# A change to a kernel

A Trainium2 kernel in raw Bass. Each change is traced through the code before it is run; then its result is given, and at the end why.

## The inputs

From the reference program:

~~~python
D_MODEL = 1024
BATCH = 1
SEQ = 512
DEPTH = 1
HEAD_DIM = 64
ROPE_DIMS = HEAD_DIM // 4
ROPE_THETA = 500000.0
NORM_EPS = 1e-6
NEG_INF = -1e30
NSA_HEADS = 8
NSA_KV_GROUPS = 2
NSA_Q_PER_KV = NSA_HEADS // NSA_KV_GROUPS
CMP_BLOCK = 32
CMP_STRIDE = 16
CMP_HIDDEN = 256
SLC_BLOCK = 64
SLC_TOPN = 16
FORCE_SCORE = 1e3
WIN = 512
NSA_QBLOCK = 64
DIL_PATTERNS = ((128, 1), (512, 4), (2048, 16))
DIL_GROUPS = len(DIL_PATTERNS)
DIL_HEADS_PER_GROUP = 4
DIL_WIDTH = DIL_HEADS_PER_GROUP * HEAD_DIM
DIL_BLOCK = 128
NSA_Q_COLS = NSA_HEADS * HEAD_DIM
NSA_KV_COLS = NSA_KV_GROUPS * HEAD_DIM
NSA_GATE_COLS = 3 * NSA_HEADS
DIL_COLS = DIL_GROUPS * 3 * DIL_WIDTH
MERGE_COLS = 2 * D_MODEL
IN_COLS = NSA_Q_COLS + 6 * NSA_KV_COLS + NSA_GATE_COLS + DIL_COLS + MERGE_COLS
PEER_HEADS = 8
PEER_NKEYS = 128
PEER_TOPK = 16
PEER_QDIM = 128
PEER_N_EXPERTS = PEER_NKEYS ** 2
PEER_CHUNK = 128
DEPTH_2 = 2
POOL_WIDTH = 512
POOL_WINDOWS = (2, 4, 8, 16)
GLA_HEADS = 4
GLA_DK = 64
def setup_inputs(seed=0):
    out = dict(first_inputs(seed))
    for name, value in second_inputs(seed + 1).items():
        if name != "x":
            out[name + "_2"] = value
    return out
def setup_inputs(seed=0):
    import zlib
    import numpy as np
    out = dict(_drawn_inputs(seed))
    spreads = {}
    factors = {'nsa_q_norm': 3.524,
     'nsa_k_norm': 4.257,
     'dil_q_norm': 3.908,
     'dil_k_norm': 4.141,
     'norm_post_ffn_2': 3.421,
     'pool_scale_2': 9.674,
     'gla_norm_2': 15.795,
     'mla_q_norm_2': 8.0,
     'mla_kv_norm_2': 8.0}
    for name, (base, spread) in spreads.items():
        noise = np.random.default_rng([zlib.crc32(name.encode()), seed]).standard_normal(out[name].shape)
        drawn = base * np.exp(spread * noise) if base else spread * noise
        out[name] = __import__('jax').numpy.asarray(drawn.astype(out[name].dtype))
    for name, factor in factors.items():
        out[name] = (out[name] * factor).astype(out[name].dtype)
    return out
~~~

## The kernel

This version passes the check below. Parts that the changes do not touch are left out, as marked.

~~~python
from contextlib import ExitStack, contextmanager
import numpy as np
import concourse.bass as bass
from concourse import mybir
F32 = mybir.dt.float32
F32R = mybir.dt.float32r
I32 = mybir.dt.int32
BF16 = mybir.dt.bfloat16
U32 = mybir.dt.uint32
ACT = mybir.ActivationFunctionType
ALU = mybir.AluOpType
AX_X = mybir.AxisListType.X
P = 128
# ... lines 14 to 16 left out
DC = D // P
HD = 64
# ... lines 19 to 40 left out
N_TILES = 18
N_FIRST, G_AT = Z_CHUNKS + 1, N_TILES
# ... lines 43 to 57 left out
    def sem(self, name):
        self.sems.append(self.nc.alloc_semaphore(f"{self.name}_{name}"))
        return self.sems[-1]
    def sb(self, name, shape, dt=F32, side=None):
        return self.stack.enter_context(self.nc.sbuf_tensor(f"{self.name}_{name}", shape, dt, side=side))
# ... lines 63 to 78 left out
    def sb(self, name, shape, dt=F32):
        return self.stacks[-1].enter_context(self.nc.sbuf_tensor(name, shape, dt))
class Steps:
    def __init__(self, eng, sem):
        self.eng, self.sem, self.base, self.n = eng, sem, 0, 0
# ... lines 84 to 101 left out
    scores_at, turned, mixed = banks
# ... lines 103 to 107 left out
        bias = [st.sb(f"bias{j}", [P, n_p]) for j in range(2)]
# ... lines 109 to 111 left out
        (zeroed, scored, max_done, exp_done, scaled, turn_done, copied_v, copied_s, mix_done, stored, dve_steps) = (
            st.sem(x) for x in ("zeroed", "scored", "max_done", "exp_done", "scaled", "turn_done", "copied_v",
                                "copied_s", "mix_done", "stored", "dve_steps"))
# ... lines 115 to 117 left out
            def _(sp):
                beside.sync(sp)
# ... lines 120 to 247 left out
def paired_attention(nc, name, C, pairs, scale, cols, ps, beside, by_scalar):
    N, SIDES, WIDE, RING = len(pairs), 2, 4 * P, 3
    K, extra = len(pairs[0].parts), int(pairs[0].extra is not None)
    chunks = [extra + -(-len(p.values) // 2) for p in pairs]
    before = [sum(chunks[:n]) for n in range(N + 1)]
    scores = ps[:, 0:2048].rearrange("p (u c) -> p u c", u=SIDES)
    mixed, turned = ps[:, 2048:2048 + P], [ps[:, at] for at in (slice(2560, 3072), slice(3072, 3584))]
    with Stage(nc, name) as st:
        probs = [st.sb(f"probs{j}", [P, SIDES, cols]) for j in range(2)]
        probs_t = [st.sb(f"probs_t{j}", [P, WIDE]) for j in range(RING)]
        top, bias, den, rden, wgt = ([st.sb(f"{x}{j}", [P, SIDES, K]) for j in range(2)]
                                     for x in ("top", "bias", "den", "rden", "wgt"))
        (scored, max_done, exp_done, inverted, weights_done, scaled, turn_done, copied_s, copied_v, chunk_mixed, stored, dve_steps) = (
            st.sem(x) for x in ("scored", "max_done", "exp_done", "inverted", "weights_done", "scaled", "turn_done", "copied_s",
                                "copied_v", "chunk_mixed", "stored", "dve_steps"))
# ... lines 263 to 274 left out
        with nc.Block() as block:
            @block.sync
            def _(sp):
                beside.sync(sp)
            @block.gpsimd
            def _(pool):
                beside.gpsimd(pool)
            @block.tensor
            def _(pe):
# ... lines 284 to 294 left out
                def turn(n, c):
# ... lines 296 to 298 left out
                    if c < extra:
                        of = pairs[n].extra[0]
# ... lines 301 to 308 left out
                def mix(n, c):
                    g = before[n] + c
                    pe.wait_ge(*copied_after(g))
                    if c == 0 and n >= 1:
                        pe.wait_ge(stored, n)
# ... lines 314 to 316 left out
                    else:
                        blocks = blocks_of(n, c)
                        for j, (_, v) in enumerate(blocks):
                            for u in range(SIDES):
                                rows, at = slice(64 * u, 64 * u + 64), (u * len(blocks) + j) * P
                                mm = nc.tensor.matmul(mixed[rows, :], v[:, rows], probs_t[g % RING][:, at:at + P],
# ... lines 323 to 329 stand in the diff
                    beside.tensor(pe, n)
                    for c in range(chunks[n]):
                        if c == extra:
                            pe.wait_ge(scaled, SIDES * (n + 1))
                        turn(n, c)
# ... lines 335 to 341 stand in the diff
                steps = Steps(dve, dve_steps)
                def largest(n):
# ... lines 344 to 347 left out
                    for u in range(SIDES):
                        of = scores[:, u, :].rearrange("p (k c) -> p k c", k=K)[:, :, 0:width]
                        steps.after(V.tensor_reduce(top[n % 2][:, u, :], of, AX_X, ALU.max, negate=True))
                        V.tensor_scalar(bias[n % 2][:, u, :], top[n % 2][:, u, :], scale, None, ALU.mult).then_inc(max_done, 1)
# ... lines 352 to 385 left out
            def _(act):
                S = nc.scalar
                def exps(n):
                    if n >= 2:
                        act.wait_ge(turn_done, before[n - 1])
                    for u in range(SIDES):
                        act.wait_ge(max_done, SIDES * n + u + 1)
                        for k, (col, width) in enumerate(pairs[n].parts):
                            ins = S.activation(probs[n % 2][:, u, col:col + width], scores[:, u, col:col + width], ACT.Exp,
                                               bias=bias[n % 2][:, u, k:k + 1], scale=scale, accum_out=den[n % 2][:, u, k:k + 1])
# ... lines 396 to 419 left out
        self.nc, self.ident, self.z, self.k_both, self.masks, self.keep = nc, ident, z, k_both, masks, keep
        self.gates, self.scale, self.bank, self.to = gates, scale, bank, to
# ... lines 422 to 494 left out
        self.hi = [st.sb(f"hi{s}", [P, D], F32R, side="right") for s in range(self.RING)]
        self.lo = [st.sb(f"lo{s}", [P, D], F32R, side="right") for s in range(self.RING)]
# ... lines 497 to 506 left out
    def high(self, act, n):
        if n >= len(self.pieces):
            return
        w = self.width(n)
        act.wait_ge(self.arrived[n % self.RAW], 16 * (n // self.RAW + 1))
        if n >= self.RING:
            act.wait_ge(self.used, n - self.RING + 1)
        self.nc.scalar.activation(self.hi[n % self.RING][:, 0:w], self.raw[n % self.RAW][:, 0:w],
                                  ACT.Copy).then_inc(self.hi_done, 1)
    def low(self, dve, n):
        if n >= len(self.pieces):
            return
        w = self.width(n)
        dve.wait_ge(self.hi_done, n + 1)
        self.nc.vector.tensor_tensor(self.lo[n % self.RING][:, 0:w], self.raw[n % self.RAW][:, 0:w],
                                     self.hi[n % self.RING][:, 0:w].bitcast(F32), ALU.subtract).then_inc(self.lo_done, 1)
    def ready(self, pe, n):
        pe.wait_ge(self.lo_done, n + 1)
        return self.hi[n % self.RING], self.lo[n % self.RING]
# ... lines 526 to 531 left out
        self.stored = [st.sem(f"stored{s}") for s in range(self.PLACES)]
# ... lines 533 to 578 left out
        self.named, self.row_done, self.gelu_done, self.weight_done, self.summed = (
            st.sem(f"slot_{x}") for x in ("named", "row_done", "gelu_done", "weight_done", "summed"))
# ... lines 581 to 640 left out
            def _(sp):
                chunks.load(sp, E0 - 1 + LOADS)
                for n in range(CHOICE_STEPS - 1):
                    hidden.store(sp, n)
                    chunks.load(sp, E0 + n + LOADS)
# ... lines 646 to 696 left out
            def _(pool):
                pool.wait_ge(direct.named, 1)
                for n in range(Direct.RING):
                    direct.gather(pool, n)
# ... lines 701 to 825 left out
    first, last = CHOICE_STEPS, KEYS
# ... lines 827 to 836 left out
        stored = [st.sem(f"stored{b}") for b in range(BUILT)]
# ... lines 838 to 841 left out
        a_hi_done, a_lo_done, turned = st.sem("a_hi_done"), st.sem("a_lo_done"), st.sem("turned")
        angles = Angles(nc, st, C2, positions, constants)
        weighing.first = [angles.angle, angles.turns, *angles.left]
# ... lines 845 to 909 left out
            def _(pool):
                for n in range(Direct.RING, 2 * Direct.SLOTS):
                    direct.gather(pool, n)
# ... lines 913 to 1033 left out
        self.nc, self.C, self.positions, self.rows = nc, C, positions, slice(MLA_ROPE0, MLA_QK)
# ... lines 1035 to 1042 left out
        for to, of in self.constants:
# ... lines 1044 to 1046 left out
        V, rows, C = self.nc.vector, self.rows, self.C
# ... lines 1048 to 1066 left out
        steps.after(V.scalar_tensor_tensor(out=left, in0=turns, scalar=-c1, in1=angle, op0=ALU.mult, op1=ALU.add))
# ... lines 1068 to 1078 left out
        self.nc, self.stream, self.at, self.x_hi, self.x_lo, self.x_rstd = nc, stream, at, x_hi, x_lo, x_rstd
        self.bank, self.m, self.gate_dram, self.stored, self.taken = bank, m, gate_dram, stored, taken
# ... lines 1081 to 1105 left out
        hi, lo = self.stream.ready(pe, self.at(c))
# ... lines 1107 to 1118 left out
        stored = self.left
# ... lines 1120 to 1145 left out
    q, k, low = y[:, Y_GQ:Y_GQ + 2, :], y[:, Y_GK:Y_GK + 2, :], y[0:16, Y_MISC, :]
# ... lines 1147 to 1175 left out
            def _(sp):
                sp.dma_start(w_sb[:, :], w_a2).then_inc(w_in, 16)
                sp.dma_start(wp_sb[:, :, :], w_pool).then_inc(wp_in, 16)
                for c in range(9):
                    gates.sync(sp, c)
# ... lines 1181 to 1188 left out
                def head_sum(h):
                    pe.wait_ge(out_taken, h + 1)
                    mmul(bank[6], C.quarter[:, 96 - 32 * h:224 - 32 * h], sq[h % 2][:, :], start=(h == 0),
                         stop=(h == 3)).then_inc(summed, 1)
# ... lines 1193 to 1387 left out
def latent_products(nc, name, C, gains, y, head_rstd, m, v, q, k, bank, stream, at, gates):
    rows, all_rows, nope = slice(MLA_ROPE0, MLA_QK), slice(0, MLA_QK), slice(0, MLA_ROPE0)
    N = MLA_HEADS + 1
# ... lines 1391 to 1394 left out
    with Stage(nc, name) as st:
        c_hi, c_lo = st.sb("c_hi", [P, 3, SEQ], F32R), st.sb("c_lo", [P, 3, SEQ], F32R)
        kv_tok = st.sb("kv_tok", [P, TT])
        ring, pair = bank[2:6], bank[6:8]
# ... lines 1399 to 1403 left out
        with nc.Block() as block:
            @block.sync
            def _(sp):
                gates.sync(sp, 9)
                for n in (at_uk, at_uk + 1, at_uv):
                    stream.load(sp, n - 1 + LOADS)
                gates.sync(sp, 10)
                for n in range(at_uq, at_uq + 4):
                    stream.load(sp, n - 1 + LOADS)
                gates.sync(sp, 11)
                gates.sync(sp, 12)
            @block.tensor
            def _(pe):
# ... lines 1417 to 1472 left out
                for n in range(N):
# ... lines 1474 to 1479 stand in the diff
                def high(latents, gain):
                    for i, c in enumerate(latents):
                        S.activation(c_hi[:, i, :], y[:, c, :], ACT.Copy, scale=gain[:, i:i + 1]).then_inc(hi_done, 1)
                high((Y_CKV, Y_CKV + 1), gains["mla_kv"])
                act.wait_ge(tok_mm, 1)
                S.activation(kv_tok[:, :], pair[0][:, 0:TT], ACT.Copy).then_inc(tok_done, 1)
                gates.scalar(act, 9)
                for n in (at_uk, at_uk + 1, at_uv):
                    stream.high(act, n + 2)
# ... lines 1489 to 1501 left out
            def _(pool):
                pool.wait_ge(silu_done, 1)
                for h in range(4):
                    pool.wait_ge(normed, h + 1)
                    nc.gpsimd.tensor_tensor(r[:, h, :], mixed[:, h, :], r[:, h, :], ALU.mult)
                for n, t in enumerate(tiles):
                    pool.wait_ge(turn_done, n + 1)
                    nc.gpsimd.tensor_tensor(t, t, C.cos2[:, :], ALU.mult).then_inc(cos_done, 1)
# ... lines 1510 to 1512 left out
                def low(n, latents, gain):
                    for i, c in enumerate(latents):
                        dve.wait_ge(hi_done, n + i + 1)
                        V.scalar_tensor_tensor(out=c_lo[:, i, :], in0=y[:, c, :], scalar=gain[:, i:i + 1],
                                               in1=c_hi[:, i, :].bitcast(F32), op0=ALU.mult, op1=ALU.subtract).then_inc(lo_done, 1)
# ... lines 1518 to 1577 left out
    return sum(w for _, w in layout)
# ... lines 1579 to 1634 left out
def lay_chunks(w, cols=None):
    if cols is not None:
        w = np.concatenate([w, np.zeros((w.shape[0], 1), w.dtype)], 1)[:, cols]
    K, N = w.shape
# ... lines 1639 to 1702 left out
    for to, of in (("l_wo", "w_o_2"), ("l_down", "w_ffn_down_2")):
# ... lines 1704 to 1711 left out
def first_pieces(A):
    out = [A["w_z"][c] for c in range(N_TILES)] + [A["w_g"][0]] + [A["w_z"][c] for c in range(N_TILES, Z_CHUNKS)]
# ... lines 1714 to 1719 left out
def project_first(nc, name, A, C, consts, x, gains, h_hi, h_lo, x_rstd, z, gate_rows, head_rstd, tok, stream, bank):
# ... lines 1721 to 1726 stand in the diff
        gains_in, shared_in, const_in, masks_in, taken, tok_mm, zsquared, hsummed, rooted = (
            st.sem(x) for x in ("gains_in", "shared_in", "const_in", "masks_in", "taken", "tok_mm", "zsquared", "hsummed", "rooted"))
        def chunk_at(n):
            return n if n < G_AT else n - 1
        with nc.Block() as block:
            @block.sync
            def _(sp):
                def load_x(k):
                    sp.dma_start(x[:, k, :], A["x_t"][:, k, :]).then_inc(x_in[k], 16)
                sp.dma_start(consts["gains1"], A["gains1"]).then_inc(gains_in, 16)
# ... lines 1737 to 1747 stand in the diff
                sp.dma_start(consts["const1"], A["const1"]).then_inc(const_in, 16)
                stream.load(sp, 4)
                stream.load(sp, 5)
                for n in range(N_FIRST):
# ... lines 1752 to 1756 left out
            def _(pe):
                def head_sum(n):
                    if n == 0:
                        pe.wait_ge(const_in, 16)
# ... lines 1761 to 1766 stand in the diff
                    if n == 5:
                        pe.wait_ge(res.rstd_done, 1)
# ... lines 1769 to 1776 stand in the diff
                    for k, at in enumerate(slices(DC)):
                        mm = three(nc, bank[n % BANKS], hi[:, at], lo[:, at], h_hi[:, k, :], h_lo[:, k, :], k == 0, k == DC - 1)
                    mm.then_inc(stream.used, 1)
            @block.scalar
            def _(act):
                def square(n):
                    act.wait_ge(taken, n + 1)
# ... lines 1784 to 1794 stand in the diff
                for n in range(2, N_FIRST):
                    stream.high(act, n + 2)
                    if n == 6:
                        act.wait_ge(tok_mm, 1)
# ... lines 1799 to 1812 stand in the diff
                        nc.vector.tensor_tensor(gate_rows, bank[n % BANKS][0:24, :], x_rstd[0:24, :], ALU.mult).then_inc(taken, 1)
                        return
                    nc.vector.tensor_tensor(z[:, chunk_at(n), :], bank[n % BANKS], x_rstd, ALU.mult).then_inc(taken, 1)
# ... lines 1816 to 1832 stand in the diff
    tiles = norm_tiles(gains)
# ... lines 1834 to 1836 left out
    with Stage(nc, name) as st:
# ... lines 1838 to 1848 left out
        spread, turned, cmp_bank = bank[4], bank[5], bank[6:8]
# ... lines 1850 to 1861 left out
        N = len(tiles)
# ... lines 1863 to 1865 left out
        with nc.Block() as block:
            @block.sync
            def _(sp):
                for c in range(2):
                    sp.dma_start(cross[c][64:P, :], source[c][0:64, :]).then_inc(crossed[c], 16)
                    sp.dma_start(cross[c][0:64, :], source[c][64:P, :]).then_inc(crossed[c], 16)
                for c, n in enumerate("kv"):
                    sp.dma_start(pe_sb[c][:, :, :], A[f"pe_{n}"]).then_inc(small_in, 16)
                    sp.dma_start(w2[c][:, :, :], A[f"w2_{n}"]).then_inc(small_in, 16)
                for n in range(N):
                    if piece_at(n) is not None:
                        stream.load(sp, piece_at(n) - 1 + LOADS)
            @block.tensor
            def _(pe):
                mmul = nc.tensor.matmul
                def spread_heads(n):
# ... lines 1882 to 1884 left out
                    of = pick[n % 2][0:2 * N, :]
# ... lines 1886 to 1930 left out
                for n in range(N):
# ... lines 1932 to 1953 left out
                    if n == 12:
                        pe.wait_ge(c_squared, 1)
                        mmul(ps_t[0][:, 0, 0:N_CMP], C.heads, csq[:, :], start=True, stop=True).then_inc(c_summed, 1)
                    if n == 13:
                        flip(1)
                    if n == 14:
                        second(1)
# ... lines 1961 to 1966 stand in the diff
                def take_values(to, of):
                    for t in range(TT):
                        S.activation(to[:, t, :], bank[t], ACT.Copy, scale=tok[:, of + t:of + t + 1]).then_inc(v_taken, 1)
                def high(c):
                    act.wait_ge(paired, c + 1)
                    S.activation(p_hi[c][:, :, :], pairs[:, :, :, :, :].rearrange("p l g b j -> p l (g b j)"), ACT.Copy).then_inc(p_hi_done, 1)
# ... lines 1973 to 2013 left out
            def _(pool):
                for n, (c, _) in enumerate(tiles):
                    pool.wait_ge(normed, n + 1)
                    if n >= 2:
                        pool.wait_ge(item_done, n - 1)
                    nc.gpsimd.tensor_tensor(by_cos[n % 2], z[:, c, :], C.cos, ALU.mult).then_inc(cos_done, 1)
                    if n == 14:
                        pool.wait_ge(c_normed, 1)
                        nc.gpsimd.tensor_tensor(ccos[:, :], cnorm[:, :], C.cos[:, ends], ALU.mult).then_inc(c_cos, 1)
# ... lines 2023 to 2108 left out
    C, view = Constants(), Packed(shared, SHARED)
    C.ident, C.ones, C.iota, C.eps = (view[n] for n in ("ident", "ones", "iota", "eps"))
    view = Packed(const1, CONST1)
    C.heads, C.turn, C.cos, C.sin, C.two_rows = (view[n] for n in ("heads", "turn", "cos", "sin", "two_rows"))
    C.mask_ident = masks["ident"]
    return C
def attention_part(nc, A, x, C, stream, consts, gains, view, masks, gate_dram, gate_stored, gate_taken, y_nsa, y_dil):
    mem = Memory(nc)
    sb = mem.sb
    with mem.scope(), nc.psum_tensor("first_ps", [P, 8 * 512], F32) as ps:
        bank = [ps[:, cols] for cols in slices(8, 512)]
# ... lines 2120 to 2131 left out
        ring = sb("merge_ring", [P, Gates.PLACES, SEQ])
# ... lines 2133 to 2136 left out
        dilated(nc, C, masks, z, v_tok, v4_tok, [slice(r, SEQ, 4) for r in range(4)], y_dil, ps, beside)
# ... lines 2138 to 2160 left out
        bank = [ps[:, at] for at in slices(8, 512)]
# ... lines 2162 to 2172 left out
            def _(sp):
                def load_gates(c):
                    if c >= PLACES:
                        sp.wait_ge(taken, 2 * (c - PLACES) + 2)
                    for j in range(2):
                        sp.dma_start(gate[place(c, j)][:, :], gate_dram[DC * j + c]).then_inc(gate_here[place(c, j)], 16)
                for stored in gate_stored:
                    sp.wait_ge(stored, 16 * (N_MERGE_GATES // len(gate_stored)))
                for c in range(PLACES):
                    load_gates(c)
                for n in range(2 * DC):
                    stream.load(sp, AT_UP + n - 1 + LOADS)
                    if 1 <= n <= DC - PLACES:
                        load_gates(n - 1 + PLACES)
# ... lines 2187 to 2272 left out
def queries(nc, name, C, stream, x, gain, h_hi, h_lo, x_rstd, n_hi, n_lo, q, direct, load_keys):
    BANKS, PLACES = 4, 3
# ... lines 2275 to 2277 left out
        bank = [ps[:, at] for at in slices(BANKS, 512)]
        turned = ps[:, BANKS * 512:]
# ... lines 2280 to 2283 left out
            def _(sp):
                load_keys(sp)
                for n in range(DC):
                    stream.load(sp, AT_QUERIES + n - 1 + LOADS)
            @block.tensor
            def _(pe):
                for n in range(DC):
                    if n >= BANKS:
                        pe.wait_ge(taken, n - BANKS + 1)
                    hi, lo = stream.ready(pe, AT_QUERIES + n)
                    for k, at in enumerate(slices(DC)):
                        mm = three(nc, bank[n % BANKS], hi[:, at], lo[:, at], h_hi[:, k, :], h_lo[:, k, :], k == 0, k == DC - 1)
                    mm.then_inc(stream.used, 1)
                    pe.wait_ge(norm_done, n + 1)
                    nc.tensor.transpose(turned[:, n * P:(n + 1) * P], normed[n % PLACES][:, 0:P], C.ident).then_inc(turn_done, 1)
            @block.scalar
            def _(act):
                for n in range(DC):
                    stream.high(act, AT_QUERIES + n + 2)
                    act.wait_ge(norm_done, n + 1)
                    nc.scalar.activation(n_hi[:, n, :], normed[n % PLACES][:, P:SEQ], ACT.Copy).then_inc(hi_done, 1)
                for half in slices(2, 512):
                    act.wait_ge(turn_done, half.stop // P)
                    nc.scalar.activation(direct.tokens[:, half], turned[:, half], ACT.Copy)
# ... lines 2308 to 2310 left out
                def low(n):
                    dve.wait_ge(hi_done, n + 1)
                    V.tensor_tensor(n_lo[:, n, :], normed[n % PLACES][:, P:SEQ], n_hi[:, n, :].bitcast(F32), ALU.subtract).then_inc(lo_done, 1)
# ... lines 2314 to 2329 left out
    sb = mem.sb
# ... lines 2331 to 2352 left out
def three(nc, out, hi, lo, x_hi, x_lo, first, last):
# ... lines 2354 to 2363 stand in the diff
    def __init__(self, nc, st, C, x, gain, hi, lo, rstd, m, m_rstd, adds, x_in=None):
        self.nc, self.C, self.x, self.gain, self.hi, self.lo = nc, C, x, gain, hi, lo
        self.rstd, self.m, self.m_rstd, self.adds, self.x_in = rstd, m, m_rstd, adds, x_in
        self.scaled, self.added, self.hi_done, self.lo_done, self.squared, self.summed, self.rooted, self.rstd_done = (
            st.sem(f"x_{x}") for x in ("scaled", "added", "hi_done", "lo_done", "squared", "summed", "rooted", "rstd_done"))
    def scale(self, dve, k):
        self.nc.vector.tensor_tensor(self.m[:, k, :], self.m[:, k, :], self.m_rstd, ALU.mult).then_inc(self.scaled, 1)
    def add(self, dve, k):
        dve.wait_ge(self.scaled, k + 1)
        self.nc.vector.tensor_tensor(self.x[:, k, :], self.x[:, k, :], self.m[:, k, :], ALU.add).then_inc(self.added, 1)
    def low(self, dve, k):
        dve.wait_ge(self.hi_done, k + 1)
        self.nc.vector.scalar_tensor_tensor(out=self.lo[:, k, :], in0=self.x[:, k, :], scalar=self.gain[:, k:k + 1],
                                            in1=self.hi[:, k, :].bitcast(F32), op0=ALU.mult,
                                            op1=ALU.subtract).then_inc(self.lo_done, 1)
    def high(self, act, k):
        if self.adds:
            act.wait_ge(self.added, k + 1)
        if self.x_in:
# ... lines 2383 to 2389 stand in the diff
                              stop=(k == DC - 1)).then_inc(self.summed, 1)
    def root(self, act, ps):
        act.wait_ge(self.summed, DC)
        self.nc.scalar.activation(self.rstd, ps, ACT.Sqrt, bias=self.C.eps[:, 0:1], scale=1.0 / D).then_inc(self.rooted, 1)
    def invert(self, dve):
        dve.wait_ge(self.rooted, 1)
# ... lines 2396 to 2405 stand in the diff
            self.total(pe, k, total)
class Leaving:
    def __init__(self, nc, st, C, m, gain, rstd, acc):
        self.nc, self.C, self.m, self.gain, self.rstd, self.acc = nc, C, m, gain, rstd, acc
        self.sq, self.root_of_one = st.sb("m_sq", [P, SEQ]), st.sb("root_of_one", [P, 1])
        self.kept, self.squared, self.added, self.summed, self.rooted = (
            st.sem(f"m_{x}") for x in ("kept", "squared", "added", "summed", "rooted"))
# ... lines 2413 to 2420 left out
    def add(self, dve, d):
        if d >= 2:
            dve.wait_ge(self.added, d - 1)
        before = self.sq_of(0) if d == 1 else self.acc
        self.nc.vector.tensor_tensor(self.acc, before, self.sq_of(d), ALU.add).then_inc(self.added, 1)
    def square(self, act, d, ps):
        if d >= 2:
            act.wait_ge(self.added, d - 1)
        self.nc.scalar.activation(self.sq_of(d), ps, ACT.Square).then_inc(self.squared, 1)
# ... lines 2430 to 2438 left out
        self.nc.scalar.activation(self.rstd, ps, ACT.Sqrt, bias=self.C.eps[:, 0:1], scale=1.0 / D).then_inc(self.rooted, 1)
# ... lines 2440 to 2467 left out
def project(nc, name, C, residual_of, stream, first, y, v_gla, bank):
    BANKS = 4
    with Stage(nc, name) as st:
        res = residual_of(st)
# ... lines 2472 to 2478 left out
        with nc.Block() as block:
            @block.sync
            def _(sp):
                for n in range(N_PROJECT):
                    stream.load(sp, first + n - 1 + LOADS)
            @block.tensor
            def _(pe):
                def chunk(n, c):
                    if c >= BANKS:
                        pe.wait_ge(taken, c - BANKS + 1)
                    hi, lo = stream.ready(pe, first + n)
                    for k, at in enumerate(slices(DC)):
                        mm = three(nc, bank[c % BANKS], hi[:, at], lo[:, at], res.hi[:, k, :], res.lo[:, k, :], k == 0,
                                   k == DC - 1)
                    mm.then_inc(stream.used, 1)
                def values(n, j):
                    hi, lo = stream.ready(pe, first + n)
                    for t, tokens in enumerate(slices(TT)):
                        for half, at in enumerate(slices(2, 512)):
                            k = 2 * j + half
# ... lines 2499 to 2505 stand in the diff
                        pe.wait_ge(res.rstd_done, 1)
                        for t, at in enumerate(slices(TT)):
                            mm = nc.tensor.matmul(tok[:, t:t + 1], res.rstd[:, at], C.ident[:, 0:1], start=True, stop=True)
# ... lines 2509 to 2533 left out
            def _(dve):
                def take(n):
                    dve.wait_ge(stream.used, first + n + 1)
                    c = chunk_at(n)
                    nc.vector.tensor_tensor(y[:, c, :], bank[c % BANKS], res.rstd, ALU.mult).then_inc(taken, 1)
                update(dve, res, stream, first)
                res.invert(dve)
                stream.low(dve, first + 3)
                take(0)
                take(1)
                for n in range(2, N_PROJECT):
                    stream.low(dve, first + n + 2)
                    if not is_gv(n):
                        take(n)
# ... lines 2548 to 2560 left out
def merge_and_out(nc, name, C, stream, first, y, wide_hi, wide_lo, m, rstd, x_rstd, gain, gate_dram, gate_stored):
# ... lines 2562 to 2564 left out
    with Stage(nc, name) as st:
# ... lines 2566 to 2568 left out
        bank = [ps[:, at] for at in slices(8, 512)]
# ... lines 2570 to 2577 left out
        with nc.Block() as block:
            @block.sync
            def _(sp):
# ... lines 2581 to 2586 left out
                for stored in gate_stored:
                    sp.wait_ge(stored, 16 * (N_GATES // len(gate_stored)))
                for j in range(BRANCHES):
                    load_gates(0, j)
                for n in range(N_MERGE):
                    stream.load(sp, first + n - 1 + LOADS)
                    if 1 <= n <= N_UP - BRANCHES:
# ... lines 2594 to 2600 stand in the diff
                    for o in range(2):
                        if n >= BRANCHES:
# ... lines 2603 to 2610 left out
                for d in range(DC):
                    leave.free(pe, d)
                    hi, lo = stream.ready(pe, first + N_UP + d)
                    for k, at in enumerate(slices(DC)):
                        if d == 0:
                            pe.wait_ge(m_lo_done, k + 1)
                        mm = three(nc, out_bank[d % 2], hi[:, at], lo[:, at], wide_hi[:, k, :], wide_lo[:, k, :], k == 0,
# ... lines 2618 to 2624 stand in the diff
                    for o in range(2):
                        s = 2 * (n % BRANCHES) + o
# ... lines 2627 to 2629 left out
                for j, s in enumerate(starts):
                    for k in range(4):
                        nc.scalar.activation(y_hi[:, 4 * j + k, :], y[:, s + k, :], ACT.Copy).then_inc(y_hi_done, 1)
# ... lines 2633 to 2671 left out
                def low(c):
                    dve.wait_ge(m_hi_done, c + 1)
                    V.tensor_tensor(wide_lo[:, c, :], so_far(c), wide_hi[:, c, :].bitcast(F32), ALU.subtract).then_inc(m_lo_done, 1)
# ... lines 2675 to 2693 left out
def ffn(nc, name, C, residual_of, stream, first, m, m_rstd, gain):
    BANKS = 6
    with Stage(nc, name) as st:
        a_hi, a_lo = st.sb("a_hi", [P, FC, SEQ], F32R), st.sb("a_lo", [P, FC, SEQ], F32R)
        res = residual_of(st)
        leave = Leaving(nc, st, C, m, gain, m_rstd, res.rstd)
        ps = st.ps("ps", [P, 8 * 512])
        bank = [ps[:, at] for at in slices(8, 512)]
# ... lines 2702 to 2710 left out
        with nc.Block() as block:
            @block.sync
            def _(sp):
                for n in range(N_FFN):
# ... lines 2715 to 2721 stand in the diff
                        pe.wait_ge(taken, n - BANKS + 1)
                    hi, lo = stream.ready(pe, first + n)
                    for k, at in enumerate(slices(DC)):
                        mm = three(nc, bank[n % BANKS], hi[:, at], lo[:, at], res.hi[:, k, :], res.lo[:, k, :], k == 0,
                                   k == DC - 1)
                    mm.then_inc(stream.used, 1)
                pe.wait_ge(res.rooted, 1)
                for d in range(DC):
                    leave.free(pe, d)
                    for part in range(DOWN_PARTS):
                        n = N_GU + DOWN_PARTS * d + part
                        kc = stream.width(first + n) // P
                        hi, lo = stream.ready(pe, first + n)
# ... lines 2735 to 2739 left out
                                       k == FC - 1)
# ... lines 2741 to 2747 stand in the diff
                    act.wait_ge(taken, 2 * i + 1)
                    nc.scalar.activation(gate_of(i), gate_of(i), ACT.Silu).then_inc(silu_done, 1)
                def high(i):
                    act.wait_ge(both_done, i + 1)
                    nc.scalar.activation(a_hi[:, i, :], both_of(i), ACT.Copy).then_inc(a_hi_done, 1)
                for k in range(DC):
                    res.high(act, k)
                    if k == 4:
                        stream.high(act, first + 2)
# ... lines 2757 to 2777 left out
            def _(dve):
# ... lines 2779 to 2789 left out
                def low(i):
                    dve.wait_ge(a_hi_done, i + 1)
                    V.tensor_tensor(a_lo[:, i, :], both_of(i), a_hi[:, i, :].bitcast(F32), ALU.subtract).then_inc(a_lo_done, 1)
# ... lines 2793 to 2802 left out
                for n in range(N_GU, N_FFN):
# ... lines 2804 to 2807 left out
                    if part == DOWN_PARTS - 1:
                        leave.keep(dve, d, out_bank[d % 2])
                        if 1 <= d < DC - 1:
# ... lines 2811 to 2833 stand in the diff
    view = Packed(const, CONST2)
    C = Constants()
    C.ident, C.ones, C.eps, C.cum, C.rev, C.same = (view[n] for n in ("ident", "ones", "eps", "cum", "rev", "same"))
    C.turn2, C.inv_freq, C.quarter = view["turn2"], view["inv_freq"], view["quarter"]
    C.inv_count = view["inv_count"].rearrange("p (g t) -> p g t", g=len(POOL_WINDOWS))
    C.mask_ident, C.causal = masks["ident"], masks["causal"]
    return C
def layers(nc, A, x, C, gains2, gate_dram, stream, out):
    with ExitStack() as base:
        right = lambda name, shape, dt=F32: base.enter_context(nc.sbuf_tensor(name, shape, dt, side="right"))
        right("right_place", [P, 56])
        base.enter_context(nc.sbuf_tensor("left_place", [P, 40], F32))
        m, m_rstd, x_rstd = right("m_rows", [P, DC, SEQ]), right("m_rstd", [P, SEQ]), right("x_rstd", [P, SEQ])
# ... lines 2847 to 2851 left out
def one_layer(nc, st, A, x, C, gains, gate_dram, stream, m, m_rstd, x_rstd, l):
    mem = Memory(nc)
    sb = mem.sb
    first = V0 + KEYS + l * N_LAYER
# ... lines 2856 to 2865 left out
    with ExitStack() as rest:
        with mem.scope():
            y = sb(f"y{l}", [P, Y_CHUNKS, SEQ])
            with mem.scope():
                v = sb(f"v{l}", [P, TT, SEQ])
                hi_of, lo_of = wide("h3")
                with hi_of as h_hi, lo_of as h_lo, nc.psum_tensor(f"mid_ps{l}", [P, 8 * 512], F32) as ps:
# ... lines 2873 to 2898 left out
def program(nc, A, out):
# ... lines 2900 to 2904 left out
    sb = mem.sb
    with mem.scope():
        x = sb("x_sb", [P, DC, SEQ])
        with Stage(nc, "stream") as st:
            st.sb("ring_place", [P, 48], side="right")
            stream = Stream(nc, st, first_pieces(A) + expert_pieces(A) + layer_pieces(A))
            with mem.scope(), ExitStack() as place:
                shared, gains1_sb = sb("shared_sb", [P, width_of(SHARED)]), sb("gains1_sb", [P, width_of(GAINS1)])
                gains1 = Packed(gains1_sb, GAINS1)
                with mem.scope():
# ... lines 2915 to 2932 left out
                    x_rstd = place.enter_context(nc.sbuf_tensor("x2_rstd", [P, SEQ], F32, side="right"))[:, :]
# ... lines 2934 to 2948 left out
~~~

## The check

Each version is built for the chip and then run in the instruction-level simulator with its race detector on. The run must end, and the outputs must be finite and agree with the reference within bounds. A version can fail by a data race, a semaphore race, a deadlock, NaN or inf, wrong values, a read of memory that it has not written, or a refusal by the build. The simulator fills memory that was never written with NaN and refuses most reads of bytes that still belong to an earlier tile.

## Change 1, to the kernel above

~~~diff
--- before.py
+++ after.py
@@ -323,7 +323,7 @@
                                                       start=(c == 0 and j == 0), stop=(c == chunks[n] - 1 and j == len(blocks) - 1))
                     mm.then_inc(chunk_mixed, 1)
                 score(0)
-                idle_products(nc, C, turned[0], 10)
+                idle_products(nc, C.mask_ident, turned[0], 10)
                 for n in range(N):
                     if n + 1 < N:
                         score(n + 1)
@@ -335,7 +335,7 @@
                         if c >= 1:
                             mix(n, c - 1)
                     mix(n, chunks[n] - 1)
-                idle_products(nc, C, turned[0], 8)
+                idle_products(nc, C.mask_ident, turned[0], 8)
             @block.vector
             def _(dve):
                 V = nc.vector
@@ -1474,6 +1474,7 @@
                     rotate(n)
                     if n == 4:
                         gates.tensor(pe, 12)
+                idle_products(nc, C.mask_ident, ring[0], 12)
             @block.scalar
             def _(act):
                 S = nc.scalar
@@ -1721,6 +1722,8 @@
     BANKS = 4
     with Stage(nc, name) as st:
         zsq = [st.sb(f"zsq{j}", [P, SEQ]) for j in range(2)]
+        zeros, warm = st.sb("zeros", [P, P], BF16), st.sb("warm", [P, 1])
+        cleared = st.sem("cleared")
         x_in = [st.sem(f"x_in{k}") for k in range(DC)]
         res = Residual(nc, st, C, x, gains["norm1"], h_hi, h_lo, x_rstd, z[:, 10:18, :], None, False, x_in)
         total, toks, heads = bank[4], bank[5][:, 0:2 * TT], bank[6]
@@ -1737,11 +1740,9 @@
                 load_x(0)
                 stream.load(sp, 0)
                 load_x(1)
-                load_x(2)
                 stream.load(sp, 1)
-                load_x(3)
                 sp.dma_start(consts["shared"], A["shared"]).then_inc(shared_in, 16)
-                for k in range(4, DC):
+                for k in range(2, DC):
                     load_x(k)
                 stream.load(sp, 2)
                 stream.load(sp, 3)
@@ -1761,6 +1762,8 @@
                     pe.wait_ge(zsquared, n + 1)
                     nc.tensor.matmul(heads, C.two_rows[:, 126 - 2 * n:254 - 2 * n], zsq[n % 2][:, :], start=(n == 0),
                                      stop=(n == N_TILES - 1)).then_inc(hsummed, 1)
+                pe.wait_ge(cleared, 1)
+                idle_products(nc, zeros[:, :], bank[7], 20)
                 pe.wait_ge(shared_in, 16)
                 res.first_two(pe, stream, 0, bank, total)
                 for n in range(2, N_FIRST):
@@ -1769,8 +1772,8 @@
                         for t, at in enumerate(slices(TT) + [slice(r, SEQ, 4) for r in range(4)]):
                             mm = nc.tensor.matmul(toks[:, t:t + 1], x_rstd[:, at], C.ident[:, 0:1], start=True, stop=True)
                         mm.then_inc(tok_mm, 1)
-                    if 3 <= n < 3 + N_TILES:
-                        head_sum(n - 3)
+                    if 4 <= n < 4 + N_TILES:
+                        head_sum(n - 4)
                     if n >= BANKS:
                         pe.wait_ge(taken, n - BANKS + 1)
                     hi, lo = stream.ready(pe, n)
@@ -1784,11 +1787,13 @@
                     if n >= 2:
                         act.wait_ge(hsummed, n - 1)
                     nc.scalar.activation(zsq[n % 2][:, :], z[:, n, :], ACT.Square).then_inc(zsquared, 1)
+                act.wait_ge(cleared, 1)
+                nc.scalar.activation(warm[:, :], zeros[:, 0:1], ACT.Copy)
                 act.wait_ge(gains_in, 16)
                 for k in range(DC):
                     res.high(act, k)
-                    if k in (0, 2, 4):
-                        stream.high(act, k // 2)
+                    if k in (0, 1, 4):
+                        stream.high(act, (0, 1, 1, 1, 2)[k])
                 act.wait_ge(shared_in, 16)
                 res.root(act, total)
                 stream.high(act, 3)
@@ -1799,14 +1804,19 @@
                         nc.scalar.activation(tok, toks, ACT.Copy)
                     if 2 <= n < 2 + N_TILES:
                         square(n - 2)
-                    if n == N_FIRST - 1:
+                    if n == N_FIRST - 2:
                         act.wait_ge(taken, G_AT + 1)
                         nc.scalar.activation(gate_rows, gate_rows, ACT.Sigmoid)
-                act.wait_ge(hsummed, N_TILES)
-                nc.scalar.activation(head_rstd, heads[0:2 * N_TILES, :], ACT.Sqrt, bias=C.eps[0:2 * N_TILES, 0:1],
-                                     scale=1.0 / HD).then_inc(rooted, 1)
+                        act.wait_ge(hsummed, N_TILES)
+                        nc.scalar.activation(head_rstd, heads[0:2 * N_TILES, :], ACT.Sqrt, bias=C.eps[0:2 * N_TILES, 0:1],
+                                             scale=1.0 / HD).then_inc(rooted, 1)
+            @block.gpsimd
+            def _(pool):
+                for k in range(DC):
+                    res.square(pool, k)
             @block.vector
             def _(dve):
+                nc.vector.memset(zeros[:, :], 0.0).then_inc(cleared, 1)
                 def take(n):
                     dve.wait_ge(stream.used, n + 1)
                     if n == G_AT:
@@ -1816,17 +1826,18 @@
                 dve.wait_ge(gains_in, 16)
                 for k in range(DC):
                     res.low(dve, k)
-                    if k in (0, 2, 4):
-                        stream.low(dve, k // 2)
+                    if k in (0, 1, 4):
+                        stream.low(dve, (0, 1, 1, 1, 2)[k])
                 res.invert(dve)
                 stream.low(dve, 3)
                 take(0)
                 take(1)
                 for n in range(2, N_FIRST):
                     stream.low(dve, n + 2)
+                    if n == N_FIRST - 1:
+                        dve.wait_ge(rooted, 1)
+                        nc.vector.reciprocal(head_rstd, head_rstd)
                     take(n)
-                dve.wait_ge(rooted, 1)
-                nc.vector.reciprocal(head_rstd, head_rstd)
 def rope_and_compress(nc, name, A, C, gains, h_hi, h_lo, z, gate_rows, head_rstd, tok, v_tok, v4_tok, gates, k_cmp, v_cmp,
                       k_both, stream, bank, places):
     PER, BLOCKS, PAIRS = SEQ // CMP_STRIDE, 2 * (SEQ // CMP_STRIDE) - 1, CMP_STRIDE // 2
@@ -1961,6 +1972,7 @@
                         pe.wait_ge(c_normed, 1)
                         mmul(ps_t[0][:, 1, 0:N_CMP], C.turn, cnorm[:, :], start=True, stop=True).then_inc(c_turned, 1)
                 turn(N - 1)
+                idle_products(nc, C.mask_ident, spread, 10)
             @block.scalar
             def _(act):
                 S = nc.scalar
@@ -2354,10 +2366,10 @@
     nc.tensor.matmul(out, hi, x_hi, start=first, stop=False)
     nc.tensor.matmul(out, hi, x_lo, start=False, stop=False)
     return nc.tensor.matmul(out, lo, x_hi, start=False, stop=last)
-def idle_products(nc, C, out, n):
-    of = C.mask_ident.unsqueeze(1).to_broadcast([P, 4, P])
+def idle_products(nc, ident, out, n):
+    of = ident.unsqueeze(1).to_broadcast([P, 4, P])
     for _ in range(n):
-        nc.tensor.matmul(out.rearrange("p (a c) -> p a c", a=4), C.mask_ident, of, start=True, stop=True)
+        nc.tensor.matmul(out.rearrange("p (a c) -> p a c", a=4), ident, of, start=True, stop=True)
 def slices(n, width=P):
     return [slice(k * width, (k + 1) * width) for k in range(n)]
 class Residual:
@@ -2383,7 +2395,11 @@
             act.wait_ge(self.x_in[k], 16)
         self.nc.scalar.activation(self.hi[:, k, :], self.x[:, k, :], ACT.Copy,
                                   scale=self.gain[:, k:k + 1]).then_inc(self.hi_done, 1)
-        self.nc.scalar.activation(self.m[:, k, :], self.x[:, k, :], ACT.Square).then_inc(self.squared, 1)
+        if not self.x_in:
+            self.nc.scalar.activation(self.m[:, k, :], self.x[:, k, :], ACT.Square).then_inc(self.squared, 1)
+    def square(self, pool, k):
+        pool.wait_ge(self.x_in[k], 16)
+        self.nc.gpsimd.tensor_tensor(self.m[:, k, :], self.x[:, k, :], self.x[:, k, :], ALU.mult).then_inc(self.squared, 1)
     def total(self, pe, k, ps):
         pe.wait_ge(self.squared, k + 1)
         self.nc.tensor.matmul(ps, self.C.ones[:, :], self.m[:, k, :], start=(k == 0),
@@ -2396,10 +2412,13 @@
         self.nc.vector.reciprocal(self.rstd, self.rstd).then_inc(self.rstd_done, 1)
         dve.wait_ge(self.rstd_done, 1)
     def first_two(self, pe, stream, first, banks, total):
-        both = [stream.ready(pe, first + j) for j in range(2)]
+        both = []
         for k, at in enumerate(slices(DC)):
             pe.wait_ge(self.lo_done, k + 1)
-            for j, (hi, lo) in enumerate(both):
+            for j in range(2):
+                if k == 0:
+                    both.append(stream.ready(pe, first + j))
+                hi, lo = both[j]
                 mm = three(self.nc, banks[j], hi[:, at], lo[:, at], self.hi[:, k, :], self.lo[:, k, :], k == 0, k == DC - 1)
                 if k == DC - 1:
                     mm.then_inc(stream.used, 1)
@@ -2499,7 +2518,7 @@
                             x_hi, x_lo = res.hi[:, k, tokens], res.lo[:, k, tokens]
                             mm = three(nc, gv[t], x_hi, x_lo, hi[:, at], lo[:, at], k == 0, k == DC - 1)
                     mm.then_inc(stream.used, 1)
-                idle_products(nc, C, bank[3], 14 if res.adds else 9)
+                idle_products(nc, C.mask_ident, bank[3], 14 if res.adds else 9)
                 res.first_two(pe, stream, first, bank, total)
                 for n in range(2, N_PROJECT):
                     if n == 5:
@@ -2594,7 +2613,7 @@
                         load_gates((n - 1) // BRANCHES + 1, (n - 1) % BRANCHES)
             @block.tensor
             def _(pe):
-                idle_products(nc, C, bank[6], 12)
+                idle_products(nc, C.mask_ident, bank[6], 12)
                 for n in range(N_UP):
                     j = n % BRANCHES
                     hi, lo = stream.ready(pe, first + n)
@@ -2618,7 +2637,7 @@
                                    k == DC - 1)
                     mm.then_inc(stream.used, 1)
                 leave.total(pe, total)
-                idle_products(nc, C, bank[2], 18)
+                idle_products(nc, C.mask_ident, bank[2], 18)
             @block.scalar
             def _(act):
                 def open_gates(n):
@@ -2715,7 +2734,7 @@
                     stream.load(sp, first + n - 1 + LOADS)
             @block.tensor
             def _(pe):
-                idle_products(nc, C, bank[5], 14)
+                idle_products(nc, C.mask_ident, bank[5], 14)
                 res.first_two(pe, stream, first, bank, x_total)
                 for n in range(2, N_GU):
                     if n >= BANKS:
@@ -2741,7 +2760,7 @@
                         mm.then_inc(stream.used, 1)
                 pe.wait_ge(taken, N_GU)
                 leave.total(pe, m_total)
-                idle_products(nc, C, bank[2], 18)
+                idle_products(nc, C.mask_ident, bank[2], 18)
             @block.scalar
             def _(act):
                 def silu(i):
@@ -2811,23 +2830,34 @@
                             leave.add(dve, d)
                 leave.invert(dve)
 def finish_x(nc, name, x, m, m_rstd, out):
+    BY_POOL, ORDER = (3, 7), (0, 1, 3, 2, 4, 5, 7, 6)
     with Stage(nc, name) as st:
-        scaled, added, stored = (st.sem(x) for x in ("scaled", "added", "stored"))
+        scaled, added, scaled_p, added_p, stored = (st.sem(x) for x in ("scaled", "added", "scaled_p", "added_p", "stored"))
+        by_vector = [k for k in range(DC) if k not in BY_POOL]
         with nc.Block() as block:
             @block.vector
             def _(dve):
                 def scale(k):
                     nc.vector.tensor_tensor(m[:, k, :], m[:, k, :], m_rstd, ALU.mult).then_inc(scaled, 1)
                 scale(0)
-                for k in range(DC):
-                    if k + 1 < DC:
-                        scale(k + 1)
-                    dve.wait_ge(scaled, k + 1)
+                for i, k in enumerate(by_vector):
+                    if i + 1 < len(by_vector):
+                        scale(by_vector[i + 1])
+                    dve.wait_ge(scaled, i + 1)
                     nc.vector.tensor_tensor(x[:, k, :], x[:, k, :], m[:, k, :], ALU.add).then_inc(added, 1)
+            @block.gpsimd
+            def _(pool):
+                for i, k in enumerate(BY_POOL):
+                    nc.gpsimd.tensor_tensor(m[:, k, :], m[:, k, :], m_rstd, ALU.mult).then_inc(scaled_p, 1)
+                    pool.wait_ge(scaled_p, i + 1)
+                    nc.gpsimd.tensor_tensor(x[:, k, :], x[:, k, :], m[:, k, :], ALU.add).then_inc(added_p, 1)
             @block.sync
             def _(sp):
-                for k in range(DC):
-                    sp.wait_ge(added, k + 1)
+                for k in ORDER:
+                    if k in BY_POOL:
+                        sp.wait_ge(added_p, BY_POOL.index(k) + 1)
+                    else:
+                        sp.wait_ge(added, by_vector.index(k) + 1)
                     sp.dma_start(out[:, k, :], x[:, k, :]).then_inc(stored, 16)
                 sp.wait_ge(stored, 16 * DC)
 def second_constants(const, masks):
~~~

### Trace

1. The hunks, in order.
 - `paired_attention`, `project`, `merge_and_out`, `ffn`: `idle_products` now gets `C.mask_ident` in place of `C`.
 - `latent_products`: 12 new idle products into `ring[0]`, which is bank 2, after the PE loop.
 - `project_first`, setup: new `zeros` (BF16 [128,128]), `warm` ([128,1]) and semaphore `cleared`.
 - `project_first`, sync: load order of `x`, stream pieces and `shared`.
 - `project_first`, PE: 20 idle products into `bank[7]`; `head_sum` is delayed from n-3 to n-4.
 - `project_first`, ACT: a warm-up Copy, stream piece 1 cast at k=1, sigmoid and root moved to n == N_FIRST-2.
 - `project_first`, GpSimd: `res.square` into `z[:, 10:18, :]`, semaphore `squared`.
 - `project_first`, DVE: memset, piece 1 at k=1, reciprocal moved to n == N_FIRST-1.
 - `rope_and_compress`: 10 idle products into `spread`, bank 4.
 - `Residual`: square is split off; `first_two` calls `ready` lazily.
 - `finish_x`: chunks 3 and 7 go to GpSimd, with semaphores `scaled_p` and `added_p`.

2. `idle_products`: the body used only `C.mask_ident`, so the call edits change nothing. Both `Constants` builders printed set `C.mask_ident = masks["ident"]`. `zeros[:, :]` is a [128,128] operand, broadcast to [128,4,128], and the output is 512 fp32 columns, one bank.

3. `zeros`: DVE runs `nc.vector.memset(zeros[:, :], 0.0).then_inc(cleared, 1)` first. PE and ACT both do `wait_ge(cleared, 1)` before reading. `warm` is written once and not read. Growth is about 260 bytes per partition. Does `bank[7]` collide with anything? The stage uses banks 0-3 (`BANKS = 4`), `bank[4]` for the total, `bank[5]` for `toks` and `bank[6]` for `heads`; 7 is free. That closes it.

4. Loads and casts: `(0, 1, 1, 1, 2)[k]` at k = 0, 1, 4 gives pieces 0, 1, 2 on ACT and DVE alike, each once and in order. The loads of x1 and piece 1 precede x2 on sync. Each x chunk has its own semaphore `x_in[k]`, so reordering mixes no counts.

5. Squares on GpSimd: `pool.wait_ge(self.x_in[k], 16)`, then SBUF times SBUF into `m[:, k, :]`, then `squared` +1. ACT no longer increments `squared` where `x_in` is set, and the other stages keep the ACT square. PE waits `squared` >= k+1. Could DVE overwrite `z[:, 10]` early? `take` follows `res.invert`, which waits `rooted`, which waits `summed` = 8, which needs all eight squares. Ordered. GpSimd touches no PSUM here, which the Trainium skill's PSUM page forbids.

6. `first_two`: at k=0 the PE waits `lo_done` 1, then `ready(first)`, products, `ready(first+1)`, products. DVE makes piece 1 right after its k=1 step, without needing PE. No cycle.

7. The `head_sum` delay. The loop is `for n in range(2, N_FIRST)`, with `if 4 <= n < 4 + N_TILES: head_sum(n - 4)`. `N_TILES = 18`, so `head_sum(0)` runs at n=4, `head_sum(8)` at n=12, and `head_sum(17)` needs n=21. Does the loop reach 21? `N_FIRST = Z_CHUNKS + 1`, and the definition of `Z_CHUNKS` is left out, so its size has to come from the shapes.

8. Width of z. Queries are 512 columns, 4 chunks. The six NSA key/value projections are 128 columns each. The dilated part is 2304 columns, of which q and k take 1536 (12 chunks) and values 768. `take_values` writes `to[:, t, :]` from a whole 512-column bank, for `v_tok` and `v4_tok`: 1024 value columns by token. That is exactly 768 dilated values plus two 128-column NSA values. Left for z are 4 + 12 + selected and window keys (2) = 18 normed tiles, matching `N_TILES = 18` and 36 head rows, plus compressed k and v, 2 chunks, the two `source` items sent to `cross`. The 24 gate columns are `w_g`, and the merge columns go through `Gates`. So `Z_CHUNKS` comes to 20 and `N_FIRST` to 21.

9. Check against the old code: `3 <= n < 3 + N_TILES` needs n=20 for `head_sum(17)`. With N_FIRST = 21 the loop's last trip is n=20, so the old delay just fits. The new delay puts the last call at n=21, outside the range. Is there a tail call after the loop? The loop ends with `mm.then_inc(stream.used, 1)` and the next printed line is `@block.scalar`; there is none. `hsummed` therefore stops at 17 (head_sum 0 to 16, at n = 4 to 20).

10. Who waits for 18? ACT at n == N_FIRST-2 = 19: `stream.high(act, 21)`, `square(17)` (waits `hsummed` 16, reached at PE n=19), then `taken` >= 19, then `act.wait_ge(hsummed, N_TILES)`, that is 18. PE at n=20 takes `hsummed` to 17 and finishes its program. ACT does not proceed.

11. The others: DVE at n=20 calls `stream.low(dve, 22)`, which waits `hi_done` >= 23. That increment comes from `stream.high(act, 22)`, in ACT's n=20 trip, behind the stuck wait. DVE also could not pass `dve.wait_ge(rooted, 1)`. The block cannot end. Were N_FIRST 22 or more, PE n=21 would issue `head_sum(17)` before its `ready`, and the wait would be met; the verdict rests on step 8.

12. Remaining places. `rope_and_compress`: `spread` is rewritten after `turn(N - 1)`; the line by which the last read of that bank is awaited is left out. `latent_products`: the last reader of `ring[0]` is likewise left out. The collision rule for one bank and quadrant would matter there, but no fault shows.

13. `finish_x`: `by_vector` = [0,1,2,4,5,6]. DVE waits `scaled` 1 to 6 and raises `added` to 6. GpSimd waits `scaled_p` 1 and 2 and raises `added_p` to 2. Sync, in `ORDER`, waits `added` 1, 2, `added_p` 1, `added` 3, 4, 5, `added_p` 2, `added` 6: each equals the count at which that chunk is done. The Pool's own read-after-write has its wait. The final 16*8 matches eight stores.

14. Weighing: the moved buffers and squares are ordered. The missing eighteenth `head_sum` leaves `hsummed` at 17 on every schedule, in the first stage, before any later bank question is met. The forecast is a deadlock, with the unseen `Z_CHUNKS` the only doubt.

Verdict before the run: it deadlocks (chance of passing: 20 in 100).

### Result

The version deadlocked.

~~~text
DeadlockException: Deadlock detected!
simulate(): machine quiescent with 9 timeline(s) still parked — deadlock:
  Core 0: ACT is stuck at I-893 (Activation, kernel.py:1811): proj_hsummed (Sem136) is 17 and must be >= 18. Everything found on this core that adds to it has run; PE I-722 (Matmult, kernel.py:1763) is the last in program order.
  Core 0: SP is stuck at I-113 (DMACopy, kernel.py:506): stream_lo_done (Sem105) is 22 and must be >= 23. DVE I-1023 (TensorTensor, kernel.py:521) would add 1, but DVE is stuck at it; 592 more instructions would add to it.
  Core 0: DVE is stuck at I-1023 (TensorTensor, kernel.py:521): stream_hi_done (Sem104) is 22 and must be >= 23. ACT I-896 (Activation, kernel.py:514) would add 1, but comes 2 instructions after I-893, where ACT is stuck; 592 more instructions would add to it.
  Core 0: PL is stuck at I-1042 (EventSemaphore, just before kernel.py:67): barrier_Pool_Activation_PE_DVE_SP_gather (Sem96) is 1 and must be >= 4. ACT I-1033 (Drain, just after kernel.py:514) would add 1, but comes 4 instructions after I-893, where ACT is stuck; 182 more instructions would add to it.
  Core 0: PE is stuck at I-1036 (EventSemaphore, just after kernel.py:2368): barrier_Pool_Activation_PE_DVE_SP_release (Sem97) is 0 and must be >= 1. PL I-10
~~~

## Trying a fix

Steps 9 and 10 found this fault: ACT's wait at 1811 is `act.wait_ge(hsummed, N_TILES)`, held at 17 of 18, and PE I-722 is the last `head_sum` matmul. The repair must issue `head_sum(17)`; a tail after the PE loop keeps the new delay.

~~~diff
--- before.py
+++ after.py
@@ -1781,4 +1781,6 @@
                         mm = three(nc, bank[n % BANKS], hi[:, at], lo[:, at], h_hi[:, k, :], h_lo[:, k, :], k == 0, k == DC - 1)
                     mm.then_inc(stream.used, 1)
+                for n in range(N_FIRST - 4, N_TILES):
+                    head_sum(n)
             @block.scalar
             def _(act):
~~~

With `N_FIRST` 21 the tail covers only 17. `square(17)` and `stream.high(act, 21)` precede ACT's wait, and PE's n=20 trip needs only piece 20 and `taken` 17, so no cycle arises. The tail's matmul carries `stop` and raises `hsummed` to 18, which frees the root, piece 22 and `rooted`. The remaining risk is hidden: the new idle products into `ring[0]` and `spread` follow reads whose waits are left out. Chance of passing: 84 in 100.

The patched version passed the check.

The run confirms that the eighteenth sum frees the block; it tests no other hunk alone, and the patched version was not run on a chip. The patch cures the fault and keeps the change: the last sum follows the products of trip 20, which is where trip 21 would have issued it. A second `head_sum` in trip 20 should also do, with a delay of three trips for the last sum; that was not run. The forecast's "needs only" is false: `head_sum(16)` there also has `pe.wait_ge(zsquared, n + 1)`, met by `square(16)` at n = 18.

## Why change 1 failed

The deciding rule, from the code and the message, is that a wait needs as many increments as it asks for. The kernel before the change used `head_sum(n - 3)`, which reaches the last tile exactly on the loop's last trip. A chip would hang as well (not run): the Trainium skill's page on hangs lists unsatisfiable semaphore waits as a usual cause.

The trace in hindsight. Steps 7 to 10 decided it, and they hold. Step 11's chain is also what the message shows. Step 8 inferred the size of `Z_CHUNKS` from shapes because its definition is left out; the message's count confirms the `N_FIRST` that follows from it. Step 12 left open the idle products into `spread` and `ring[0]`, resting on unseen lines; the patched version keeps both and the checker raised nothing, which settles nothing about the chip.

To carry over. When a software-pipelined call inside a loop is delayed by one more trip, compute the trip on which its last item falls, compare it with the loop's last trip, and recount the increments against every wait for the full total.
